# A change to a kernel

A Trainium2 kernel in raw Bass. Each change is traced through the code before it is run; then its result is given, and at the end why.

## The inputs

From the reference program:

~~~python
D_MODEL = 2048
BATCH = 1
SEQ = 512
DEPTH = 1
N_META = 16
CHUNK = 64
N_HEADS_A = 8
HEAD_DIM_K = 128
HEAD_DIM_V = 128
QK_DIM = N_HEADS_A * HEAD_DIM_K
V_DIM = N_HEADS_A * HEAD_DIM_V
CONV_K = 4
POOL_WINDOWS = (2, 4, 8, 16)
N_POOL_GROUPS = 4
POOL_GROUP_DIM = 256
POOL_DIM = N_POOL_GROUPS * POOL_GROUP_DIM
FFN_DIM = -(-(8 * D_MODEL) // (3 * 256)) * 256
RMS_EPS = 1e-6
L2_EPS = 1e-6
IN_SIZES = (QK_DIM, QK_DIM, V_DIM, V_DIM, N_HEADS_A, N_HEADS_A, POOL_DIM, D_MODEL, D_MODEL)
IN_DIM = QK_DIM * 2 + V_DIM * 2 + N_HEADS_A * 2 + POOL_DIM + D_MODEL * 2
kernel_name = 'hybrid_gated_deltanet_multiscale_pool_block'
_drawn_inputs = setup_inputs
def setup_inputs(seed: int = 0) -> dict:
    key = jax.random.key(seed)
    ks = jax.random.split(key, 20)
    f32 = jnp.float32
    nrm = lambda k, shape, scale: jax.random.normal(k, shape, f32) * scale
    gain = lambda k, shape: 1.0 + 0.02 * jax.random.normal(k, shape, f32)
    dt_init = jnp.exp(jax.random.uniform(ks[5], (DEPTH, N_HEADS_A), f32, np.log(1e-3), np.log(1e-1)))
    return {
        'x': nrm(ks[0], (BATCH, SEQ, D_MODEL), 1.0),
        'meta_tokens': nrm(ks[1], (N_META, D_MODEL), 1.0),
        'norm_mix_w': gain(ks[2], (DEPTH, D_MODEL)),
        'w_in': nrm(ks[3], (DEPTH, D_MODEL, IN_DIM), D_MODEL ** -0.5),
        'conv_w': nrm(ks[4], (DEPTH, CONV_K, 2 * QK_DIM + V_DIM), CONV_K ** -0.5),
        'a_log': jnp.log(jax.random.uniform(ks[6], (DEPTH, N_HEADS_A), f32, 1.0, 16.0)),
        'dt_bias': dt_init + jnp.log(-jnp.expm1(-dt_init)),
        'o_norm_w': gain(ks[7], (DEPTH, HEAD_DIM_V)),
        'w_proj_a': nrm(ks[8], (DEPTH, V_DIM, D_MODEL), V_DIM ** -0.5),
        'pool_w': nrm(ks[9], (DEPTH, N_POOL_GROUPS, POOL_GROUP_DIM, POOL_GROUP_DIM), POOL_GROUP_DIM ** -0.5),
        'pool_scale': gain(ks[10], (DEPTH, POOL_DIM)),
        'w_proj_b': nrm(ks[11], (DEPTH, POOL_DIM, D_MODEL), POOL_DIM ** -0.5),
        'w_out': nrm(ks[12], (DEPTH, D_MODEL, D_MODEL), D_MODEL ** -0.5),
        'norm_ffn_w': gain(ks[13], (DEPTH, D_MODEL)),
        'w_ffn_gate': nrm(ks[14], (DEPTH, D_MODEL, FFN_DIM), D_MODEL ** -0.5),
        'w_ffn_up': nrm(ks[15], (DEPTH, D_MODEL, FFN_DIM), D_MODEL ** -0.5),
        'w_ffn_down': nrm(ks[16], (DEPTH, FFN_DIM, D_MODEL), FFN_DIM ** -0.5),
        'norm_final_w': gain(ks[17], (D_MODEL,)),
    }
def setup_inputs(seed=0):
    import zlib
    import numpy as np
    out = dict(_drawn_inputs(seed))
    spreads = {}
    factors = {'norm_mix_w': 3.821,
     'o_norm_w': 27.66,
     'pool_scale': 22.708,
     'norm_ffn_w': 14.935,
     'norm_final_w': 7.997}
    for name, (base, spread) in spreads.items():
        noise = np.random.default_rng([zlib.crc32(name.encode()), seed]).standard_normal(out[name].shape)
        drawn = base * np.exp(spread * noise) if base else spread * noise
        out[name] = __import__('jax').numpy.asarray(drawn.astype(out[name].dtype))
    for name, factor in factors.items():
        out[name] = (out[name] * factor).astype(out[name].dtype)
    return out
~~~

## The kernel

This version passes the check below. Parts that the changes do not touch are left out, as marked.

~~~python
from contextlib import ExitStack
from dataclasses import dataclass
import numpy as np
import concourse.bass as bass
from concourse import mybir
from concourse.alu_op_type import AluOpType as ALU
F32 = mybir.dt.float32
F32R = mybir.dt.float32r
ACT = mybir.ActivationFunctionType
AX = mybir.AxisListType
P = 128
META = 16
# ... lines 13 to 15 left out
D = 2048
# ... lines 17 to 32 left out
UNIT = 256
BLOCK = 512
# ... lines 35 to 43 left out
TT = SEQ // P
CH = SEQ // P
GH = 4
# ... lines 47 to 61 left out
UNITS = 2 * PAIRS
STEADY = 4
A11, A12, S2, S1, S3, S4, A22 = range(7)
OUT_KAPPA, DN_KAPPA = (4, 4), (2, 4, 4, 4, 4, 4)
OUT_UNITS, DN_UNITS = 2 * len(OUT_KAPPA), 2 * len(DN_KAPPA)
ORDER = ("b11", "b21", "t2", "t1", "t3", "b22", "t4")
LAST_ORDER = ("b11", "b21", "t1", "t2", "b22", "t3", "t4")
H_11, H_12, H_22, H_21 = range(4)
READ = dict(b11=H_11, b21=H_11, t2=H_12, t1=H_22, t3=H_22, b22=H_12, t4=H_21)
# ... lines 71 to 73 left out
SQ_H, SQ_F = TT + 1, TT + 1 + 2 * TT
STORED0, GATE0, MG_STORED = FREE["gates_stored"] + 16 * N_GATES, 16 * N_MERGE, 32 * N_MERGE
@dataclass
class Rows:
# ... lines 78 to 87 left out
    def units(self):
        return 2 * len(self.kappa)
    def first_pair(self, b):
        return sum(self.kappa[:b])
    def order(self, m):
        return LAST_ORDER if m == self.units() - 1 else ORDER
    def count(self, m, what):
        return 7 * m + self.order(m).index(what) + 1
OUT = Rows(OUT_KAPPA, (2, 2), G_OUT, G_OUT, 0, 0, (0,) * 6, (16,) * (TT + 1) + (0, 0), 0, 0)
DN = Rows(DN_KAPPA, (6, 2), HL0 + 4 * UNITS, USED0 + 7 * UNITS, 4 * OUT_UNITS, 7 * OUT_UNITS,
          tuple(n + 16 * len(range(i, 4 * OUT_UNITS, 6)) for i, n in enumerate(OUT.raw_before)),
          tuple(n + 32 * len(OUT_KAPPA) for n in OUT.act_before), 16 * 4, 32 * N_MERGE)
SEMAPHORES = """
rows_landed ab_landed small_landed consts_built rows_turned vectors_ready vectors_more x_squared x_rms_a x_rms
x_diag x_turned x_weighted x_hi x_lo x_lo_v h_summed hi_ready lo_ready chunk_used a_done a_copied conv_step
conv_done qkv_ready ab_hi ab_lo ab_product ab_copied ab_done logits_copied ab_vec ab_act meta_staged meta_pe
meta_vec meta_act meta_pool staged qkv_turned gates_summed q_squared k_squared norms_a norms_summed
norms_ready q_eps_ready sums_copied g_differenced g_masked decay_exp decay_ready last_differenced decays_small
nbeg_ready beta_k_ready vb_ready kd_factor kd_ready kk_done kq_done nt_ready pt_ready s_products rhs_ready
qs_ready n_turned z_masked z_ready z_kept z_product mask_ready x_ready v_copied v_ready vx_product vn_product
vn_ready o_product ds_product o_ready state_ready o_squared o_sum o_mean o_rms o_scaled o_turned o_stored
# ... lines 109 to 115 stand in the diff
    ctx = ExitStack()
    with ctx:
        S = {n: ctx.enter_context(nc.semaphore(n)) for n in SEMAPHORES}
        landed = [ctx.enter_context(nc.semaphore(f"weights_landed{i}")) for i in range(SLOTS)]
# ... lines 120 to 123 left out
        h_dram = nc.dram_tensor("h_dram", [P, 4, 2, 2, BLOCK], F32).ap()
        mg_dram = nc.dram_tensor("mg_dram", [2, 7, N_MERGE, P, UNIT], F32).ap()
        act_dram = nc.dram_tensor("act_dram", [2, 7, PAIRS, P, UNIT], F32).ap()
        gates_dram = nc.dram_tensor("gates_dram", [2 * D, SEQ], F32).ap()
        top = [(nc.sbuf_base + 63) // 64 * 64]
        def place(name, shape, dtype=F32, at=None):
            size = int(np.prod(shape[1:])) * 4
            offset = top[0] if at is None else at
            if at is None:
                top[0] += (size + 63) // 64 * 64
            return nc.alloc_sbuf_tensor_at(name, shape, dtype, offset=offset)
        raw_base = top[0]
# ... lines 136 to 147 left out
        rms = place("rms", [P, 16])
# ... lines 149 to 167 left out
        hn_at = top[0]
# ... lines 169 to 246 left out
        s_at = hn_at + 64
# ... lines 248 to 264 left out
        t2s = [place(f"t2_{i}", [P, HEADS, P], at=a) for i, a in enumerate(two_at)]
        lo_2s = [place(f"lo_2_{i}", [P, HEADS, P], F32R, at=a) for i, a in enumerate(two_at)]
        hi_2s = [place(f"hi_2_{i}", [P, HEADS, P], F32R, at=a + 4096) for i, a in enumerate(two_at)]
# ... lines 268 to 278 left out
        act_hl = [place(f"act_hl{i}", [P, 2, 4, UNIT], F32R, at=hn_at + i * 8192) for i in range(7)]
        t3_buf = place("t3_buf", [P, 4, BLOCK], at=hn_at + 7 * 8192)
        hq = place("hq", [P, 4, 2, 2, BLOCK], at=hn_at + 4 * 16384)
        ring_at = [(whi_at, whi_at + 8192), (wlo_at, ext_at), (hn_at + 6 * 16384, hn_at + 6 * 16384 + 8192)]
        dn_hi = [place(f"dn_hi{i}", [P, 4, BLOCK], F32R, at=a[0]) for i, a in enumerate(ring_at)]
        dn_lo = [place(f"dn_lo{i}", [P, 4, BLOCK], F32R, at=a[1]) for i, a in enumerate(ring_at)]
# ... lines 285 to 291 stand in the diff
        PS = ctx.enter_context(nc.psum_tensor("psum", [P, 8, 512], F32))
        def bank(i, heads=GH):
            return PS[:, i, :].rearrange("p (h c) -> p h c", h=4)[:, 0:heads, :]
        def after(engine, name, count, before=0):
            if not (isinstance(count, int) and count <= 0):
                engine.wait_ge(S[name], before + count)
        def half_of(units, group):
            return HL0 + 4 * (units - 1) + group + 1
        BUFFERS = {"out": (out_raw, out_hi, out_lo, out_t1, out_t3, out_act, h),
                   "dn": (dn_raw, dn_hi, dn_lo, t1_buf, t3_buf, act_hl, hq)}
        def rows_buffers(st):
            return BUFFERS["out" if st is OUT else "dn"]
# ... lines 304 to 309 stand in the diff
            return slice(first, first + BLOCK)
        def rows_bank(st, m, what):
            if what in ("t1", "b22"):
                return 4
            return st.b_bank[min(m, 1)] if what == "b21" else (0, 6)[m % 2]
        def rows_source(st, m, what):
            raws, _, _, t1, t3, _, _ = rows_buffers(st)
            return {"b11": rows_block(st, m, 0)[0], "t2": rows_block(st, m, 1)[0], "b21": rows_block(st, m, 2)[0],
                    "b22": rows_block(st, m, 3)[0], "t1": t1, "t4": t1, "t3": t3}[what]
        HALVES = ((H_11, H_12), (H_21, H_22))
        def h_of(buf, t, q):
            return buf[:, HALVES[t // 2][q // 2], t % 2, q % 2, :]
        def zb_bank(i):
            return PS[:, 2 + i % 6, :]
        def turn_bank(u, q):
            return bank(q if TT < u < TT + 3 else 4 + q)
# ... lines 326 to 344 left out
        ssf = small[:, 112:112 + 4 * TT]
# ... lines 346 to 360 left out
        out_v = out[0].rearrange("(t p) d -> p t d", p=P)
# ... lines 362 to 374 left out
        def _(sp):
# ... lines 376 to 382 left out
            for name, count in FREE.items():
                sp.sem_inc(S[name], count)
            load_x(0, meta_tokens, META)
            load_x(1, x_v[:, 0, :], P)
            sp.dma_start(rows_a[:, :], conv_w[0].rearrange("j (m p) -> (j m) p", p=P)).then_inc(S["rows_landed"], 16)
            at = 0
            for v, n in ((norm_mix_w[0], KT), (norm_ffn_w[0], KT), (pool_scale[0], HEADS), (o_norm_w[0], 1)):
                sp.dma_start(rows_b[at:at + n, :], v.rearrange("(m p) -> m p", p=P)).then_inc(S["rows_landed"], 16)
# ... lines 391 to 438 left out
            def h_load(st, np_, places):
                for c in places:
                    t0, j = ((0, 0), (0, 1), (2, 1), (2, 0))[c]
                    dst = rows_buffers(st)[6][:, c, :, np_, :]
                    src = x_v[:, t0:t0 + 2, dn_cols(np_, j)] if st is OUT else h_dram[:, c, :, np_, :]
                    sp.dma_start(dst, src).then_inc(S[HQ_LANDED[np_]], 16)
            def rows_loads(st):
                for m in range(st.units()):
                    if st is OUT and m == 0:
                        sp.wait_ge(S["lo_ready"], st.group + st.count(m, "b11"))
                        rows_load(st, 1, 2)
                        sp.wait_ge(S["dn_t"], st.sums + 4)
                        sp.wait_ge(S["lo_ready"], st.group + st.count(m, "t2"))
# ... lines 452 to 456 left out
                        sp.wait_ge(S["lo_ready"], st.group + st.count(m, "b22"))
                        rows_load(st, 2, 1)
                        continue
                    if m + 1 < st.units():
                        sp.wait_ge(S["lo_ready"], st.group + st.count(m, "b11"))
                        rows_load(st, m + 1, 2)
                    reload = m % 2 == 1 and m + 1 < st.units()
                    def reload_act(q):
                        if reload:
                            b = (m + 1) // 2
                            sp.wait_ge(S["chunk_used"], st.used + 7 * m + q + 1)
# ... lines 468 to 471 left out
                    if m + 1 < st.units():
                        sp.wait_ge(S["dn_t"], st.sums + 4 * m + 4)
                        sp.wait_ge(S["lo_ready"], st.group + st.count(m, "t2"))
# ... lines 475 to 479 left out
                    if m + 2 < st.units():
                        sp.wait_ge(S["lo_ready"], st.group + st.count(m, "b22"))
# ... lines 482 to 485 left out
            sp.wait_ge(S["chunk_used"], G_MERGE)
# ... lines 487 to 501 left out
            sp.wait_ge(S["chunk_used"], G_OUT - 2)
            h_load(OUT, 0, (H_11, H_12, H_22, H_21))
            sp.wait_ge(S["chunk_used"], G_OUT)
# ... lines 505 to 511 left out
            def ffn_load(j, g):
                v = (fg_v, fu_v)[g]
                cols = slice(UNIT * j, UNIT * (j + 1)) if isinstance(j, int) else bass.ds(UNIT * j, UNIT)
                for half in range(2):
                    rows = slice(HEADS * half, HEADS * (half + 1))
                    sp.dma_start(fraw[g][:, rows, :], v[:, rows, cols]).then_inc(ffn_landed[g], 16)
            sp.wait_ge(S["dn_t"], 4 * OUT_UNITS)
            sp.wait_ge(S["lo_ready"], G_OUT + OUT.count(OUT_UNITS - 1, "b21"))
            sp.wait_ge(S["chunk_used"], G_OUT + OUT.count(OUT_UNITS - 1, "b11"))
            ffn_load(0, 0)
            for c, what, sem in ((H_11, "b21", "gates_stored"), (H_12, "b22", "gates_stored"), (H_22, "t3", "h_stored"),
                                 (H_21, "t4", "h_stored")):
                sp.wait_ge(S["dn_read"], OUT.count(OUT_UNITS - 1, what))
# ... lines 525 to 535 left out
            rows_load(DN, 0, 0)
            rows_load(DN, 0, 1)
            sp.wait_ge(S["lo_ready"], half_of(UNITS, 3))
            rows_load(DN, 0, 2)
            rows_load(DN, 0, 3)
            sp.wait_ge(S["comb_stored"], MG_STORED + 32 * DN_KAPPA[0])
            for q, what in enumerate(ORDER):
                sp.wait_ge(S["chunk_used"], USED0 + 7 * (UNITS - 1) + min(q // 2 + 1, 4))
                act_load(DN, 0, what)
            sp.wait_ge(S["chunk_used"], USED0 + 7 * UNITS - 2)
            h_load(DN, 0, (H_11, H_12))
            sp.wait_ge(S["chunk_used"], USED0 + 7 * UNITS - 1)
            h_load(DN, 0, (H_22, H_21))
            h_load(DN, 1, (H_11, H_12, H_22, H_21))
            sp.wait_ge(S["chunk_used"], USED0 + 7 * UNITS)
            rows_load(DN, 1, 0)
            rows_load(DN, 1, 1)
            rows_loads(DN)
            sp.wait_ge(S["comb_stored"], MG_STORED + 32 * PAIRS)
            sp.dma_start(scalew[:, :], norm_final_w.partition_broadcast(P)).then_inc(S["rows_landed"], 16)
# ... lines 556 to 563 stand in the diff
            built = [0]
            def const(ins):
                built[0] += 1
                ins.then_inc(S["consts_built"], 1)
                pool.wait_ge(S["consts_built"], built[0])
            const(pool.memset(ident[:], 0.0))
            const(pool.affine_select(out=ident[:], in_=ident[:], compare_op=ALU.not_equal, fill=1.0, base=0,
# ... lines 571 to 574 left out
            def rms_of(u, rows, total, ready, count):
                pool.wait_ge(S[ready], count)
                pool.tensor_scalar(rms_a[0:rows, u:u + 1], total, 1.0 / D, RMS_EPS, ALU.mult, ALU.add) \
                    .then_inc(S["x_rms_a"], 1)
                pool.wait_ge(S["x_rms_a"], u + 1)
                pool.tensor_tensor(rms[0:rows, u:u + 1], rms_a[0:rows, u:u + 1], minus_half[0:rows, 0:1], ALU.pow) \
                    .then_inc(S["x_rms"], 1)
            def lo_quads(u, ybuf, cols, n):
# ... lines 583 to 634 left out
            def stage(n, hf):
# ... lines 636 to 644 left out
                for b, t0 in ((7, QT), (8, K_T), (6, VT)):
                    pool.tensor_copy(B[b][:], qkv[:, t0 + h0:t0 + h0 + GH, tok]).then_inc(S["staged"], 1)
# ... lines 647 to 693 left out
            for i in range(HEADS):
# ... lines 695 to 697 left out
                for l in range(g + 1):
                    s = 1 << l
                    dst = win[l % 2]
# ... lines 701 to 707 left out
            with pool.Fori(0, N_MERGE) as u:
                for m in range(2):
                    pool.wait_ge(S["yb_gated"], FREE["yb_gated"] + 2 * u + m + 1)
                    after(pool, "comb_stored", 32 * u)
                    dst = mg[:, (M_A11, M_A12)[m]:(M_A21, M_A22)[m] + 1, :]
# ... lines 713 to 718 left out
            for t in range(TT):
                pool.wait_ge(S["f_mean"], t + 1)
                pool.tensor_tensor(rms[:, 9 + t:10 + t], rms_a[:, 9 + t:10 + t], minus_half[:, 0:1], ALU.pow) \
                    .then_inc(S["f_rms"], 1)
        @block.scalar
        def _(act):
            def split(g, g_static, whi=whi, wlo=wlo):
                s = slot(g_static)
                if isinstance(g, int):
                    act.wait_ge(landed[s], 16 * (g // SLOTS + 1))
                    if g >= SLOTS:
                        act.wait_ge(S["chunk_used"], g - (SLOTS - 1))
                else:
                    act.wait_ge(landed[s], 4 * (g - g_static % SLOTS) + 16)
                    act.wait_ge(S["chunk_used"], g - (SLOTS - 1))
                act.activation(whi[s][:], raw[s][:], ACT.Copy).then_inc(S["hi_ready"], 1)
            def square_tile(u):
                rows = META if u == 0 else P
                act.wait_ge(x_landed[u], 16)
                if u > 0:
                    act.wait_ge(S["x_squared"], u)
                act.activation(x_junk[0:rows, :], xt[u][0:rows, :], ACT.Square, accum_out=ssq[0:rows, u:u + 1]) \
                    .then_inc(S["x_squared"], 1)
            def hi_quads(u, ybuf, cols, n):
                for q in range(4):
                    act.wait_ge(S["x_weighted"], 4 * u + q + 1)
                    act.activation(hn_hi[:, 4 * q:4 * q + 4, cols], ybuf[q][:, :, 0:n], ACT.Copy).then_inc(S["x_hi"], 1)
# ... lines 746 to 870 left out
            def z_unit(u, beside):
                for c in range(4):
                    beside(c)
                    if c == 3:
# ... lines 875 to 878 left out
                        for m in range(2):
                            act.wait_ge(S["z_y"], FREE["z_y"] + 2 * u + m + 1)
                            act.activation(tile_of(o_hi, 2 * u + m), zy[:, m, :], ACT.Copy).then_inc(S["z_hi"], 1)
                    split(G_Z + 4 * u + c + 4, c, *((whi_m, wlo_m) if isinstance(u, int) else (whi, wlo)))
            def zb_tiles(c):
                for i in range(2 * c, 2 * c + 2):
                    act.wait_ge(S["zb_y"], i + 1)
                    act.activation(zb_hi[:, i, :], zb_y[i % 2], ACT.Copy).then_inc(S["zb_hi"], 1)
# ... lines 887 to 889 left out
            def rows_split(st, m, what):
                x, k = st.count(m, what) - 1, st.kappa[m // 2]
                if what in ("b11", "b21", "b22"):
                    _, sem, count = rows_block(st, m, ("b11", "", "b21", "b22").index(what))
                    act.wait_ge(sem, count)
                else:
                    act.wait_ge(S["dn_t"], st.sums + 4 * m + ("t1", "t3", "t2", "t4").index(what) + 1)
                if x >= 3:
                    act.wait_ge(S["chunk_used"], st.used + x - 2)
                elif st is OUT:
                    act.wait_ge(S["chunk_used"], (G_MERGE, G_OUT, G_OUT)[x])
                else:
                    act.wait_ge(S["chunk_used"], USED0 + 7 * (UNITS - 1) + (2, 5, 7)[x])
                act.activation(rows_buffers(st)[1][x % 3][:, 0:k, :], rows_source(st, m, what)[:, 0:k, :], ACT.Copy) \
                    .then_inc(S["hi_ready"], 1)
            def merge_act(u, splits=True):
                for c in range(4):
                    if c == 3:
# ... lines 908 to 915 left out
                        act.activation(mg_hi[:], mg[:, 0:7, :], ACT.Copy, scale=0.5).then_inc(S["merged_hi"], 1)
# ... lines 917 to 920 left out
                for hl, src in enumerate((mg_hi, mg_lo)):
                    dst = mg_dram[hl, :, u] if isinstance(u, int) else \
                        mg_dram[hl, :, bass.ds(u, 1)].rearrange("c o p t -> (c o) p t")
                    act.dma_start(dst.rearrange("c p t -> p c t"), src[:].bitcast(F32)).then_inc(S["comb_stored"], 16)
# ... lines 925 to 928 left out
            def square_h(t, part):
                before, count = ((7 * (OUT_UNITS - 1), 0) if part == 0 else
                                 (0, OUT.count(OUT_UNITS - 1, ("b22", "t4")[t // 2])))
                act.wait_ge(S["dn_read"], before + count)
                act.wait_ge(S["x_squared"], SQ_H + squared[0])
                first = 2 * (t // 2)
                act.activation(h_junk[:], h[:, first:first + 2, t % 2, part, :], ACT.Square,
                               accum_out=ssq[:, 5 + 2 * t + part:6 + 2 * t + part]).then_inc(S["x_squared"], 1)
# ... lines 937 to 946 left out
            def split_a(j, g):
                n = 2 * j + g
                act.wait_ge(ffn_landed[g], GATE0 + 32 * j + 32)
                if isinstance(n, int) and n == 0:
                    act.wait_ge(S["chunk_used"], USED0 - 1)
                else:
                    act.wait_ge(S["chunk_used"], USED0 + 7 * n - 5)
                act.activation(hi_a[:], fraw[g][:, :, 0:P], ACT.Copy).then_inc(S["hi_ready"], 1)
            def split_2(n):
                act.wait_ge(S["t_done"], 3 * (n + 1) - 1)
                after(act, "chunk_used", 7 * n - 4, USED0)
                act.activation(two(hi_2s, n)[:], two(t2s, n)[:], ACT.Copy).then_inc(S["hi_ready"], 1)
            def split_b(n):
                act.wait_ge(S["t_done"], 3 * (n + 1) - 2)
                if isinstance(n, int) and n == 0:
                    act.wait_ge(S["chunk_used"], USED0 - 1)
                else:
                    act.wait_ge(S["chunk_used"], USED0 + 7 * n - 2)
                act.activation(hi_b[:].rearrange("p (a k) n -> p a k n", a=2), t13[:], ACT.Copy).then_inc(S["hi_ready"], 1)
            def split_c(n, g):
                act.wait_ge(S["t_done"], 3 * (n + 1) - 0)
                if isinstance(n, int) and n == 0:
                    act.wait_ge(S["chunk_used"], USED0 - 1)
                else:
                    act.wait_ge(S["chunk_used"], USED0 + 7 * n)
                act.activation(hi_c[:], fraw[g][:, :, P:UNIT], ACT.Copy).then_inc(S["hi_ready"], 1)
            def evict_p1(n, g):
                act.wait_ge(S["chunk_used"], USED0 + 7 * n + 1)
                after(act, "c_done", 3 * n - 1)
                act.activation(e0[:], PS[:, 3 * g, 0:UNIT], ACT.Copy).then_inc(S["evicted"], 1)
            def evict_u2(n, g):
                act.wait_ge(S["chunk_used"], USED0 + 7 * n + 3)
                after(act, "c_done", 3 * n)
                act.activation(e1[:], PS[:, 3 * g, 0:UNIT], ACT.Copy).then_inc(S["evicted"], 1)
            def evict_q5(n, g):
                act.wait_ge(S["chunk_used"], USED0 + 7 * n + 4)
                act.wait_ge(S["c_done"], 3 * n + 1)
                act.activation(e0[:], PS[:, 3 * g + 2, 0:UNIT], ACT.Copy).then_inc(S["evicted"], 1)
# ... lines 985 to 996 left out
            def silu(j):
                act.wait_ge(S["c_done"], 3 * (2 * j + 1) - 0)
                act.activation(sg[:, 0:3, :], sg[:, 0:3, :], ACT.Silu).then_inc(S["silu"], 1)
                act.wait_ge(S["chunk_used"], USED0 + 14 * j + 7)
                after(act, "comb_sum", 4 * j)
                act.activation(sg[:, C_21, :], PS[:, 0, 0:UNIT], ACT.Silu).then_inc(S["silu"], 1)
            def comb_high(j):
                act.wait_ge(S["comb_sum"], 4 * j + 4)
                act.wait_ge(S["comb_stored"], MG_STORED + 32 * j)
                act.activation(comb_hi[:], comb[:], ACT.Copy).then_inc(S["comb_hi"], 1)
            def comb_store(j):
# ... lines 1008 to 1010 left out
                for hl, src in enumerate((comb_hi, comb_lo)):
                    dst = act_dram[hl, :, pair] if isinstance(j, int) else \
                        act_dram[hl, :, pair].rearrange("c o p t -> (c o) p t")
                    act.dma_start(dst.rearrange("c p t -> p c t"), src[:].bitcast(F32)).then_inc(S["comb_stored"], 16)
# ... lines 1015 to 1030 left out
            for n, (c, t, kh) in enumerate(A_PIECES[0:4]):
                act.wait_ge(S["x_weighted"], 4 * (TT + 1 + t) + 2 * kh + 2)
                act.activation(s_piece(s_hi, c, t), y_piece(t, kh), ACT.Copy).then_inc(S["x_hi"], 1)
            for t in range(2, TT):
                square_h(t, 1)
            def s_high(c, source, count):
                act.wait_ge(S["s_sum"], count)
                act.activation(s_hi[c][:], source, ACT.Copy).then_inc(S["x_hi"], 1)
            def first_unit_act():
# ... lines 1040 to 1043 left out
                for c, t, kh in A_PIECES[4:6]:
                    act.activation(s_piece(s_hi, c, t), y_piece(t, kh), ACT.Copy).then_inc(S["x_hi"], 1)
# ... lines 1046 to 1056 left out
            pair_act(PAIRS - 1, False, True)
            last = PAIRS - 1
            for q, what in enumerate(ORDER):
                rows_split(DN, 0, what)
                if q == 2:
# ... lines 1062 to 1081 stand in the diff
                s = slot(g_static)
                dve.wait_ge(S["hi_ready"], g + 1)
                dve.tensor_tensor(wlo[s][:], raw[s][:], whi[s][:].bitcast(F32), ALU.subtract).then_inc(S["lo_ready"], 1)
            def diagonal(u, rows=P):
                dve.wait_ge(S["x_rms"], u + 1)
                dve.tensor_scalar(diag[u][0:rows, 0:rows], ident[0:rows, 0:rows], rms[0:rows, u:u + 1], None,
                                  ALU.mult).then_inc(S["x_diag"], 1)
            def weight_quads(u, ybuf, w, cols, n):
                for q in range(4):
# ... lines 1091 to 1093 left out
                    dve.tensor_tensor(ybuf[q][:, :, 0:n], bank(4 + q)[:, :, 0:n],
                                      w[:, 4 * q:4 * q + 4].unsqueeze(2).broadcast_to([P, 4, n]), ALU.mult) \
                        .then_inc(S["x_weighted"], 1)
                for q in range(2, 4):
                    dve.wait_ge(S["x_hi"], 4 * u + q + 1)
                    dve.tensor_tensor(hn_lo[:, 4 * q:4 * q + 4, cols], ybuf[q][:, :, 0:n],
                                      hn_hi[:, 4 * q:4 * q + 4, cols].bitcast(F32), ALU.subtract) \
# ... lines 1101 to 1162 left out
            def meta_dve():
                count = [0]
                def meta(ins):
                    count[0] += 1
                    ins.then_inc(S["meta_vec"], 1)
                    dve.wait_ge(S["meta_vec"], count[0])
# ... lines 1169 to 1212 left out
            def gdn_dve(n, hf):
# ... lines 1214 to 1235 left out
                dve.tensor_tensor(B[6][:], bank(2), heads_of(bh), ALU.mult).then_inc(S["vb_ready"], 1)
# ... lines 1237 to 1243 left out
                dve.tensor_tensor(B[5][:], bank(1), heads_of(ged_k), ALU.mult).then_inc(S["kd_ready"], 1)
# ... lines 1245 to 1247 left out
                dve.tensor_tensor(B[10][:], bank(2), B[9][:], ALU.mult).then_inc(S["nt_ready"], 1)
                dve.wait_ge(S["kq_done"], v + 1)
                dve.tensor_tensor(B[4][:], bank(3), B[9][:], ALU.mult).then_inc(S["pt_ready"], 1)
# ... lines 1251 to 1261 left out
                dve.tensor_tensor(XB[0][:], bank(0), mask_buf[0][:], ALU.mult).then_inc(S["x_ready"], 1)
# ... lines 1263 to 1341 left out
            def rows_sum(st, m, what):
                k, (t1, t3) = st.kappa[m // 2], (b[:, 0:st.kappa[m // 2], :] for b in rows_buffers(st)[3:5])
                b11, b12, b21, b22 = (rows_block(st, m, i) for i in range(4))
# ... lines 1345 to 1375 left out
            def rows_read(st, m, q):
                what = st.order(m)[q]
                dst = rows_buffers(st)[6][:, READ[what], :, m % 2, :]
                first = rows_bank(st, m, what)
                dve.wait_ge(S["chunk_used"], st.used + 7 * m + q + 1)
                dve.wait_ge(S[HQ_LANDED[m % 2]], st.hq_before + 16 * 4)
                if 7 * m + q > 0:
                    dve.wait_ge(S["dn_read"], st.read + 7 * m + q)
                dve.tensor_tensor(dst, dst, PS[:, first:first + 2, :], ALU.subtract if what in ("t2", "t3") else ALU.add) \
                    .then_inc(S["dn_read"], 1)
# ... lines 1386 to 1449 left out
            def sum_of_h(t):
                dve.wait_ge(S["x_squared"], SQ_H + TT + t + 1)
                dve.tensor_reduce(rms_a[:, TT + 1 + t:TT + 2 + t], ssq[:, 5 + 2 * t:7 + 2 * t], AX.X, ALU.add) \
                    .then_inc(S["h_summed"], 1)
            def t_pair(j, g):
# ... lines 1455 to 1458 left out
                else:
                    dve.wait_ge(S["chunk_used"], USED0 + 7 * n - 2)
# ... lines 1461 to 1535 left out
            def c_11(j, g):
# ... lines 1537 to 1539 left out
                dve.wait_ge(S["chunk_used"], USED0 + 7 * n + 2)
                dve.wait_ge(S["evicted"], 3 * n + 1)
                dve.tensor_tensor((sg, comb)[g][:, C_11, :], e0[:], PS[:, 3 * g + 1, 0:UNIT], ALU.add).then_inc(S["c_done"], 1)
# ... lines 1543 to 1560 left out
            def up_products(j):
                dve.wait_ge(S["silu"], 2 * (j + 1) - 1)
                dve.wait_ge(S["c_done"], 6 * j + 6)
                dve.tensor_tensor(comb[:, 0:3, :], comb[:, 0:3, :], sg[:, 0:3, :], ALU.mult).then_inc(S["ay_done"], 1)
                dve.wait_ge(S["silu"], 2 * (j + 1) - 0)
                dve.wait_ge(S["chunk_used"], USED0 + 14 * j + 14)
                dve.tensor_tensor(sg[:, C_21, :], sg[:, C_21, :], PS[:, 3, 0:UNIT], ALU.mult).then_inc(S["ay_done"], 1)
                dve.wait_ge(S["ay_done"], 2 * (j + 1) - 1)
                dve.wait_ge(S["ay_done"], 2 * (j + 1) - 0)
# ... lines 1570 to 1578 left out
            def unit_dve(j, g, last=False, begun=False, begin=lambda: None, beside=lambda: None):
                n = 2 * j + g
                dst = (sg, comb)[g]
# ... lines 1582 to 1589 left out
                dve.wait_ge(S["chunk_used"], USED0 + 7 * n + 5)
                dve.wait_ge(S["evicted"], 3 * n + 3)
                dve.tensor_tensor(dst[:, C_22, :], e0[:], PS[:, 3 * g, 0:UNIT], ALU.subtract).then_inc(S["c_done"], 1)
# ... lines 1593 to 1595 left out
                dve.wait_ge(S["chunk_used"], USED0 + 7 * n + 6)
                dve.wait_ge(S["evicted"], 3 * n + 2)
                dve.tensor_tensor(dst[:, C_12, :], PS[:, 3 * g + 2, 0:UNIT], e1[:], ALU.subtract).then_inc(S["c_done"], 1)
# ... lines 1599 to 1605 left out
                    unit_dve(j, 0, begin=lambda: up_products(j - 1), beside=lambda: comb_low(j - 1))
                unit_dve(j, 1, last)
            pair_dve(0, True)
            for j in range(1, STEADY // 2):
                pair_dve(j)
# ... lines 1611 to 1638 stand in the diff
                pe.wait_ge(S["x_diag"], u + 1)
                for q in range(4):
                    if u not in (0, TT + 1):
                        pe.wait_ge(S["x_weighted"], 4 * u + q - 3)
                    for i in range(4):
# ... lines 1644 to 1652 left out
            def first_unit(g, halves, outs, done, last_tiles, beside=lambda c: None, between=lambda: None):
                for i in range(2):
# ... lines 1655 to 1657 left out
                    for c in range(4):
# ... lines 1659 to 1671 left out
                        if i == 1:
                            ins.then_inc(S["chunk_used"], 1)
                        else:
                            beside(c)
            def chunk_products(g, g_static, j, n_chunks, moving, outs, done, freed):
                s = slot(g_static)
                pe.wait_ge(S["lo_ready"], g + 1)
                for m in range(2):
                    if j == 0:
                        freed(m)
                    for k in range(4):
# ... lines 1683 to 1686 left out
                        for i, (lhs, mv) in enumerate(((w[0], hi), (w[0], lo), (w[1], hi))):
# ... lines 1688 to 1693 left out
                            if end and m == 1:
                                ins.then_inc(S["chunk_used"], 1)
# ... lines 1696 to 1700 left out
            pe.wait_ge(S["rows_landed"], 80)
# ... lines 1702 to 1779 left out
            def gdn_pe(n, hf):
# ... lines 1781 to 1796 left out
                pe.matmul(PS[:, 4, 8:16], upper[:, P - 1:P].broadcast_to([P, P]), gcur[hf], start=True, stop=True).then_inc(S["gates_summed"], 1)
# ... lines 1798 to 1912 left out
            def rows_products(st, beside=lambda m, q: None):
                _, his, los, _, _, acts, _ = rows_buffers(st)
                for m in range(st.units()):
                    k = st.kappa[m // 2]
# ... lines 1917 to 1925 stand in the diff
                            pe.wait_ge(S["dn_read"], st.read + st.count(m - back, last_of))
                        elif st is OUT:
                            if m == 1:
                                pe.wait_ge(S["yb_gated"], FREE["yb_gated"] + 2 * N_MERGE)
                            elif what == "t1":
                                pe.wait_ge(S["ya_gated"], FREE["ya_gated"] + 2 * N_MERGE)
                        elif m == 1:
                            if what == "b11":
                                pe.wait_ge(S["dn_read"], st.read + st.count(0, "b21"))
                            else:
                                pe.wait_ge(S["ay_done"], 2 * PAIRS)
                        elif what == "b11":
                            pe.wait_ge(S["silu"], 2 * PAIRS)
                        elif what == "t1":
                            pe.wait_ge(S["c_done"], 3 * UNITS)
                        for t in range(2):
                            out = PS[:, base + t, :]
                            for i in range(k):
                                a_hi, a_lo = (acts[c][:, hl, i, P * t:P * (t + 1)] for hl in range(2))
                                w_hi, w_lo = his[x % 3][:, i, :], los[x % 3][:, i, :]
# ... lines 1946 to 1952 stand in the diff
            def turn_h(tiles):
                for t in tiles:
                    turn_quads(TT + 1 + t, lambda k: h_of(h, t, k // 4)[:, P * (k % 4):P * (k % 4 + 1)], P)
            rows_products(OUT, lambda m, q: turn_h(range(2)) if m == OUT_UNITS - 1 and q == 5 else None)
            S_DONE = {A11: ("x_lo", 3), A12: ("x_lo", 4), S2: ("x_lo_v", 1), S1: ("x_lo_v", 2), S3: ("x_lo_v", 3),
                      S4: ("x_lo_v", 4), A22: ("x_lo_v", 5)}
            def product(c, w_hi, w_lo, k0, out, start, stop, first=False):
# ... lines 1960 to 1966 left out
                ins.then_inc(S["chunk_used"], 1)
            def unit_pe(j, g, first=False, beside=lambda: None):
# ... lines 1969 to 1977 left out
                pe.wait_ge(S["evicted"], 3 * (n + 1) - 2)
# ... lines 1979 to 1982 left out
                pe.wait_ge(S["evicted"], 3 * (n + 1) - 1)
                product(S3, hi_b, lo_b, HEADS, a, False, False, first)
                pe.wait_ge(S["lo_ready"], half_of(n + 1, 3))
                pe.wait_ge(S["evicted"], 3 * (n + 1) - 0)
                product(S4, hi_c, lo_c, HEADS, c, False, True, first)
                pe.wait_ge(S["c_done"], 3 * (n + 1) - 1)
# ... lines 1989 to 2013 left out
~~~

## The check

Each version is built for the chip and then run in the instruction-level simulator with its race detector on. The run must end, and the outputs must be finite and agree with the reference within bounds. A version can fail by a data race, a semaphore race, a deadlock, NaN or inf, wrong values, a read of memory that it has not written, or a refusal by the build. The simulator fills memory that was never written with NaN and refuses most reads of bytes that still belong to an earlier tile.

## Change 1, to the kernel above

~~~diff
--- before.py
+++ after.py
@@ -109,7 +109,7 @@
 gate_done gate_freed gates_stored p_done p_copied window_step pooled_ready z_done z_silu z_y z_hi z_lo zb_done
 zb_y zb_hi zb_lo ya_done yb_done ya_gated yb_gated merged_sum mg_sum merged_hi merged_lo xr_landed h_stored
 s_sum comb_sum comb_hi comb_lo comb_stored dn_t dn_read f_summed f_mean f_rms f_scaled out_stored t_done
-evicted c_done silu ay_done hq_landed
+evicted c_done silu ay_done hq_landed f_weighed f_copied dn_last
 """.split()
 def hybrid_block(nc, x, meta_tokens, norm_mix_w, w_in, conv_w, a_log, dt_bias, o_norm_w, w_proj_a, pool_w,
                  pool_scale, w_proj_b, w_out, norm_ffn_w, w_ffn_gate, w_ffn_up, w_ffn_down, norm_final_w, out):
@@ -285,7 +285,7 @@
         t1_buf = place("t1_buf", [P, 4, BLOCK], at=ext_at + 8192)
         dn_raw_at = (raw_base, raw_base + 8192, after_s, after_s + 8192, wlo_at + 8192, mixer_consts_at)
         dn_raw = [place(f"dn_raw{i}", [P, 4, BLOCK], at=a) for i, a in enumerate(dn_raw_at)]
-        ot = [place(f"ot{i}", [P, D], at=s_at + i * 8192) for i in range(TT)]
+        ot = place("ot", [P, TT, 2, 2, BLOCK], at=s_at)
         scalew = place("scalew", [P, D], at=after_s + 16384)
         f_junk = place("f_junk", [P, BLOCK], at=after_s + 16384 + 8192)
         assert top[0] <= nc.sbuf_usable_end, (top[0], nc.sbuf_usable_end)
@@ -304,6 +304,7 @@
         def rows_block(st, m, i):
             x = 4 * m + i
             return rows_buffers(st)[0][x % 6], dn_landed[x % 6], st.raw_before[x % 6] + 16 * (x // 6 + 1)
+        LAST_BANK = 0
         HQ_LANDED = ("xr_landed", "hq_landed")
         def dn_cols(np_, j):
             first = BLOCK * np_ + 2 * BLOCK * j
@@ -556,8 +557,9 @@
             for t in range(TT):
                 for i in range(2):
                     cols = slice(D // 2 * i, D // 2 * (i + 1))
+                    sp.wait_ge(S["f_copied"], t + 1)
                     sp.wait_ge(S["f_scaled"], 2 * t + i + 1)
-                    sp.dma_start(out_v[:, t, cols], ot[t][:, cols]).then_inc(S["out_stored"], 16)
+                    sp.dma_start(out_v[:, t, cols], ot[:, t, i].rearrange("p a n -> p (a n)")).then_inc(S["out_stored"], 16)
             sp.wait_ge(S["out_stored"], 16 * 2 * TT)
         @block.gpsimd
         def _(pool):
@@ -1062,20 +1064,34 @@
                     comb_high(last)
                 if q == 3:
                     comb_store(last)
+            squares = iter(range(4 * TT))
+            def square_f(t, place_, a, read):
+                n, col = next(squares), 4 * t + 2 * a + place_ % 2
+                act.wait_ge(S["dn_read"], DN.read + 7 * (DN_UNITS - 2 + a) + read)
+                if n > 0:
+                    act.wait_ge(S["x_squared"], SQ_F + n)
+                act.activation(f_junk[:], hq[:, place_, t % 2, a, :], ACT.Square,
+                               accum_out=ssf[:, col:col + 1]).then_inc(S["x_squared"], 1)
+            def scale_f(t):
+                act.wait_ge(S["f_weighed"], 2 * (1 - t // 2) + 2)
+                act.wait_ge(S["f_rms"], t + 1)
+                act.activation(ot[:, t, :, 0, :], ot[:, t, :, 0, :], ACT.Copy, scale=rms[:, 9 + t:10 + t]) \
+                    .then_inc(S["f_copied"], 1)
             for m in range(1, DN_UNITS):
                 for what in DN.order(m):
+                    if m == DN_UNITS - 1 and what in ("t3", "t4"):
+                        for place_ in ((H_11, H_12) if what == "t3" else (H_21, H_22)):
+                            for t in ((0, 1) if what == "t3" else (2, 3)):
+                                square_f(t, place_, 0, 7)
                     rows_split(DN, m, what)
-            n = 0
-            for m in (DN_UNITS - 2, DN_UNITS - 1):
-                for t0, place_, read in ((0, H_11, 2), (0, H_12, 5), (2, H_22, 6), (2, H_21, 7)):
-                    act.wait_ge(S["dn_read"], DN.read + 7 * m + (7 if m == DN_UNITS - 2 else read))
-                    for i in range(2):
-                        if n > 0:
-                            act.wait_ge(S["x_squared"], SQ_F + n)
-                        col = 4 * (t0 + i) + 2 * (m % 2) + place_ % 2
-                        act.activation(f_junk[:], hq[:, place_, i, m % 2, :], ACT.Square,
-                                       accum_out=ssf[:, col:col + 1]).then_inc(S["x_squared"], 1)
-                        n += 1
+            for t, place_, read in ((0, H_11, 2), (1, H_11, 2), (0, H_12, 5), (1, H_12, 5)):
+                square_f(t, place_, 1, read)
+            scale_f(0)
+            scale_f(1)
+            for t, place_, read in ((2, H_22, 6), (3, H_22, 6), (2, H_21, 8), (3, H_21, 9)):
+                square_f(t, place_, 1, read)
+            scale_f(2)
+            scale_f(3)
         @block.vector
         def _(dve):
             def split(g, g_static, whi=whi, wlo=wlo):
@@ -1611,28 +1627,56 @@
             with dve.Fori(STEADY // 2, PAIRS - 1) as j:
                 pair_dve(j)
             pair_dve(PAIRS - 1, False, True)
+            def weigh_f(place_):
+                t, i = (0, place_) if place_ in (H_11, H_12) else (2, H_21 - place_)
+                dve.wait_ge(S["rows_landed"], 96)
+                dve.wait_ge(S["dn_read"], DN.read + 7 * (DN_UNITS - 1))
+                dve.tensor_tensor(ot[:, t:t + 2, i, 0, :], hq[:, place_, :, 0, :],
+                                  scalew[:, 2 * BLOCK * i:2 * BLOCK * i + BLOCK].unsqueeze(1).broadcast_to([P, 2, BLOCK]),
+                                  ALU.mult).then_inc(S["f_weighed"], 1)
             def beside_down(m, q):
                 if m == 0 and q == 3:
                     comb_low(PAIRS - 1)
+                if m == DN_UNITS - 1 and q >= 5:
+                    weigh_f((H_21, H_22)[q - 5])
             rows_begin(DN)
             up_products(PAIRS - 1)
             rows_dve(DN, beside_down)
-            for q in range(4, 7):
-                rows_read(DN, DN_UNITS - 1, q)
-            dve.wait_ge(S["rows_landed"], 96)
-            for t in range(TT):
+            def mean_f(t):
                 dve.wait_ge(S["x_squared"], SQ_F + 8 + 4 * (t // 2) + (3 + t % 2))
                 dve.tensor_reduce(rms_s[:, t:t + 1], ssf[:, 4 * t:4 * t + 4], AX.X, ALU.add).then_inc(S["f_summed"], 1)
                 dve.wait_ge(S["f_summed"], t + 1)
                 dve.tensor_scalar(rms_a[:, 9 + t:10 + t], rms_s[:, t:t + 1], 1.0 / D, RMS_EPS, ALU.mult, ALU.add) \
                     .then_inc(S["f_mean"], 1)
+            def scale_f(t):
                 dve.wait_ge(S["f_rms"], t + 1)
                 for i in range(2):
-                    place_ = HALVES[t // 2][i]
-                    cols = slice(D // 2 * i, D // 2 * (i + 1))
-                    dve.scalar_tensor_tensor(ot[t][:, cols].rearrange("p (a n) -> p a n", a=2), hq[:, place_, t % 2, :, :],
-                                             rms[:, 9 + t:10 + t], scalew[:, cols].rearrange("p (a n) -> p a n", a=2),
-                                             ALU.mult, ALU.mult).then_inc(S["f_scaled"], 1)
+                    cols = slice(2 * BLOCK * i + BLOCK, 2 * BLOCK * (i + 1))
+                    dve.scalar_tensor_tensor(ot[:, t, i, 1, :], hq[:, HALVES[t // 2][i], t % 2, 1, :], rms[:, 9 + t:10 + t],
+                                             scalew[:, cols], ALU.mult, ALU.mult).then_inc(S["f_scaled"], 1)
+            def last_read(bank, t, used, read):
+                dst = hq[:, H_21, t, 1, :]
+                dve.wait_ge(S["chunk_used"], DN.used + 7 * (DN_UNITS - 1) + used)
+                dve.wait_ge(S["dn_read"], DN.read + 7 * (DN_UNITS - 1) + read)
+                return dve.tensor_tensor(dst, dst, PS[:, bank + t, :], ALU.add)
+            rows_read(DN, DN_UNITS - 1, 4)
+            weigh_f(H_11)
+            weigh_f(H_12)
+            mean_f(0)
+            mean_f(1)
+            scale_f(0)
+            scale_f(1)
+            rows_read(DN, DN_UNITS - 1, 5)
+            chain = rows_bank(DN, DN_UNITS - 1, "t3")
+            last_read(chain, 0, 6, 6).then_inc(S["dn_last"], 1)
+            last_read(chain, 1, 6, 6).then_inc(S["dn_last"], 1)
+            for t in range(2):
+                dve.wait_ge(S["dn_last"], 1 + t)
+                last_read(LAST_BANK, t, 7 + t, 6 + t + (t > 0)).then_inc(S["dn_read"], 1)
+            mean_f(2)
+            mean_f(3)
+            scale_f(2)
+            scale_f(3)
         @block.tensor
         def _(pe):
             def turn_quads(u, src, rows):
@@ -1917,9 +1961,14 @@
                     for q, what in enumerate(st.order(m)):
                         x, c, base = 7 * m + q, COMBO[what], rows_bank(st, m, what)
                         start = BANK_FREE[what] is None
+                        at_end = st is DN and m == st.units() - 1
+                        if at_end and what == "t4":
+                            start, base = True, LAST_BANK
                         pe.wait_ge(S["lo_ready"], st.group + x + 1)
                         pe.wait_ge(act_landed[c], st.act_before[c] + 32 * (m // 2 + 1))
-                        if not start:
+                        if at_end and what == "t4":
+                            pe.wait_ge(S["dn_read"], st.read + st.count(m - 1, "t4"))
+                        elif not start:
                             pe.wait_ge(S["dn_read"], st.read + st.count(m, BANK_FREE[what]))
                         elif m >= 2 or m == 1 and what == "t1" or m == 1 and what == "b21" and st is OUT:
                             back, last_of = {"b11": (2, "t4"), "b21": (1, "b21"), "t1": (1, "b22")}[what]
@@ -1946,7 +1995,9 @@
                                 pe.matmul(out, a_hi, w_hi, start=start and i == 0, stop=False, skip_group_check=True)
                                 pe.matmul(out, a_hi, w_lo, start=False, stop=False, skip_group_check=True)
                                 ins = pe.matmul(out, a_lo, w_hi, start=False, skip_group_check=True,
-                                                stop=i == k - 1 and what in ("b21", "b22", "t4"))
+                                                stop=i == k - 1 and (what in ("b21", "b22", "t4") or at_end and what == "t3"))
+                            if at_end and what == "t4" and t == 0:
+                                ins.then_inc(S["chunk_used"], 1)
                         ins.then_inc(S["chunk_used"], 1)
                         beside(m, q)
             BANK_FREE = {"b11": None, "t2": "b11", "t3": "t2", "t4": "t3", "b21": None, "t1": None, "b22": "t1"}
~~~

### Trace

**1. Hunks in order, without judgement.**
- Three new semaphores: `f_weighed`, `f_copied`, `dn_last`.
- `ot` becomes one tile `[P, TT, 2, 2, BLOCK]` at `s_at`, still 32768 bytes per partition.
- `LAST_BANK = 0` is new.
- sp's stores also wait for `f_copied` and take `ot[:, t, i]`.
- ScalarE: `square_f` runs the squares in a new order; `scale_f` scales column block a=0 in place.
- VectorE: `weigh_f` (a=0 times weight), `mean_f`, `scale_f` (a=1), and `last_read`, which splits the final H_21 read into four.
- TensorE: in the last DN unit `t4` goes to banks 0 and 1 with `start` True and a changed wait; `t3` gets `stop`; `t4` increments `chunk_used` once per t.

**2. The last unit's banks.** `DN_UNITS` = 12, so the last m is 11, with `LAST_ORDER` b11, b21, t1, t2, b22, t3, t4. For odd m, `(0, 6)[m % 2]` puts b11, t2 and t3 in banks 6 and 7. b21 is in 2 and 3, t1 and b22 in 4 and 5. Banks 0 and 1 last held m=10's chain. Is that chain read before the new t4 starts? The new wait is `st.read + st.count(m - 1, "t4")` = DN.read + 77, which is every read of m=10. Closed. t=0 and t=1 are different banks, so a VectorE read of bank 0 while TensorE fills bank 1 does not meet the same-bank rule of the Trainium skill's PSUM page.

**3. Is the arithmetic of the split kept?** Before, t4 accumulated onto b11+t2+t3 in banks 6 and 7, and H_21 took the sum. Now H_21 takes `PS[:, chain + t]` after t3 and then `PS[:, LAST_BANK + t]`, both with `ALU.add`. The sum is the same. With `start` True on i=0 for each t, each bank's bits are cleared before its own group only.

**4. `chunk_used`.** Before t4 the count is DN.used + 77 + 6 = 83. t4 at t=0 increments its own last matmul to 84, and the later `ins.then_inc` falls on the t=1 matmul, giving 85. `last_read` waits with used = 6, 6, 7, 8, that is 83, 83, 84, 85. All can be met.

**5. `weigh_f` and its counts.** It waits for `DN.read + 7 * (DN_UNITS - 1)` = +77, all of m=10, and reads `hq[:, place_, :, 0, :]`, the half that m=10 completed. Calls come as H_21, H_22, H_11, H_12. `scale_f(t)` on ScalarE waits `2 * (1 - t // 2) + 2`: 4 for t=0 and 1, 2 for t=2 and 3. These match the call order. `HALVES` gives i=0 for H_21 and i=1 for H_22, as `H_21 - place_` does.

**6. Where does `ot` lie?** `s_at = hn_at + 64`, and `act_hl[i]` is at `hn_at + i * 8192`. So `ot[:, 2:4]` overlays `act_hl[2]` and `act_hl[3]`. `weigh_f(H_21)` runs beside m=11, q=5. The loads `min(q // 2 + 1, 4)` suggest that t2 and t1 use indices 2 and 3. t2 is q=3 of `LAST_ORDER`. At q=5 the ring reuse in `rows_split` proves only `chunk_used` ≥ used + x − 2 = +80, which is t1 done, not t2. Whether VectorE has already read t2 by then depends on `rows_dve`, which is left out, as is `COMBO`. This is a possible race, not a proven one.

**7. The squares.** The first eight are the a=0 pieces, n = 0 to 7. Then come H_11 t0, H_11 t1, H_12 t0, H_12 t1 (counts 9 to 12). `mean_f(0)` waits SQ_F+11 and `mean_f(1)` SQ_F+12, which match. For t=2 and 3 the counts are 15 and 16, the H_21 squares in that order. The a=1 squares of t=0 and 1 wait for `dn_read` +77+2 and +77+5, and `rows_read(DN, DN_UNITS - 1, 4)` supplies the 5 before `mean_f(0)`. No cycle in this part.

**8. `dn_read` at the tail.** In m=11 each `rows_read` increments once, and `rows_read(q)` waits for 77+q before it runs. After q=0 to 5 the count is DN.read + 77 + 6 = 83. The two chain reads increment `dn_last`, not `dn_read`, and wait for `read` = 6: met.

Now the loop `last_read(LAST_BANK, t, 7 + t, 6 + t + (t > 0))`:
- t=0: read = 6, wait 83, met. `dn_last` ≥ 1, met. It increments `dn_read` to 84, relative 7.
- t=1: read = 6 + 1 + 1 = 8, wait 85. The count is 84.

Who else could add the missing one? The only printed increments of `dn_read` are in `rows_read` and in this loop. The missing increment is that of the t=1 read itself, which stands behind the wait on the same VectorE queue. An unseen additional increment would have let `rows_read`'s serial waits and the old squares' `read` values (6 for t3, 7 for t4) pass a read early, so the old numbering argues against one. The wait is never met.

**9. ScalarE's side of the same counts.** `(2, H_21, 8)` waits DN.read + 77 + 8 = 85 and `(3, H_21, 9)` waits 86. With one increment per t the highest total is 85, relative 8. Even if the VectorE wait were passed, the t=3 square would ask for 9 and never start. Then `x_squared` stops below SQ_F+16, `mean_f(3)` does not run, `f_copied` and `f_scaled` stay short, and sp's stores of the later tiles wait. This is a second independent stall.

**10. Remaining places.** sp waits for `f_copied` t+1 and `f_scaled` 2t+i+1, which match the issue order. `ot[:, t, i]` is a contiguous 1024 columns and corresponds to `cols`. Operands are legal: `scalar_tensor_tensor` reads SBUF only, and each `last_read` has one PSUM input.

**11. Weighing.** The overlay of `weigh_f` on `act_hl` may be a race, but rests on unseen lines. The wait for `dn_read` relative 8, with only 7 increments before it, cannot be met on any schedule, and ScalarE's 9 exceeds the final total as well. The forecast is that VectorE stops at the second read of `LAST_BANK` and the run does not end.

Verdict before the run: it deadlocks (chance of passing: 4 in 100).

### Result

The version failed with a data race.

~~~text
RaceCondition: Single-core race (core 0)
WRITE(ot_249) without proper synchronization with prior op READ(act_hl2_229) which is PE instruction #16677, but this WRITE is only synchronized with PE instructions through #16675.
Prior Instruction I-12229 :  PE Matmult out=[dt.float32@psum_set+3072:[[4096, 128], [1, 512]]] in=[dt.float32r@dn_lo2_241_set:[[2048, 128], [1, 512]], dt.float32r@act_hl2_229_set:[[2048, 128], [1, 128]]] start_tensor_calc=False stop_tensor_calc=False tile_size=(128, 128) tile_position=(0, 0) 
Current Instruction I-5745 : DVE TensorTensor wait:S[dn_read]>=105 out=[dt.float32@ot_249_set+4096:[[8192, 128], [2048, 2], [1, 512]]] in=[dt.float32@hq_235_set+6144:[[8192, 128], [1024, 2], [1, 512]], dt.float32@scalew_250_set:[[2048, 128], [0, 2], [1, 512]]] op=AluOpType.mult  update:S[f_weighed]++1
~~~

## Trying a fix

Step 6 found it: `weigh_f(H_21)` writes `ot` at +4096, over `act_hl2`, while t2's matmul #16677 reads it. #16675 likely ends t1, count +80; `weigh_f` needs t2's +81. Steps 8 and 9 found the tail's `dn_read` one too high; that needs mending too.

~~~diff
--- before.py
+++ after.py
@@ -1089,5 +1089,5 @@
             scale_f(0)
             scale_f(1)
-            for t, place_, read in ((2, H_22, 6), (3, H_22, 6), (2, H_21, 8), (3, H_21, 9)):
+            for t, place_, read in ((2, H_22, 6), (3, H_22, 6), (2, H_21, 7), (3, H_21, 8)):
                 square_f(t, place_, 1, read)
             scale_f(2)
@@ -1632,4 +1632,5 @@
                 dve.wait_ge(S["rows_landed"], 96)
                 dve.wait_ge(S["dn_read"], DN.read + 7 * (DN_UNITS - 1))
+                dve.wait_ge(S["chunk_used"], DN.used + DN.count(DN_UNITS - 1, "t2"))
                 dve.tensor_tensor(ot[:, t:t + 2, i, 0, :], hq[:, place_, :, 0, :],
                                   scalew[:, 2 * BLOCK * i:2 * BLOCK * i + BLOCK].unsqueeze(1).broadcast_to([P, 2, BLOCK]),
@@ -1673,5 +1674,5 @@
             for t in range(2):
                 dve.wait_ge(S["dn_last"], 1 + t)
-                last_read(LAST_BANK, t, 7 + t, 6 + t + (t > 0)).then_inc(S["dn_read"], 1)
+                last_read(LAST_BANK, t, 7 + t, 6 + t).then_inc(S["dn_read"], 1)
             mean_f(2)
             mean_f(3)
~~~

At +81 all of b11, b21, t1 and t2 have finished, so the overlaid tiles are free. The lo part of t2 is likely issued before q=5, so the new wait should be satisfiable. The tail's `dn_read` then runs 6, 7, 8, matching both VectorE and ScalarE. The main risks are left-out placement of `beside` and what `f_junk`, now used earlier, overlays. Passing is likely. Chance of passing: 80 in 100.

The patched version passed the check.

The run confirms the three hunks together; none was tested alone, and the patched version was not run on a chip. The `chunk_used` wait orders `weigh_f` after t2 and cures the race; the corrected `dn_read` counts cure the hang. `weigh_f(H_21)` gives up its overlap with t2; the later calls stand behind waits at least as high. That t2 is the reader can be read from the message: PSUM offset 3072 is bank 6, and of the last unit's products in that bank only b11 and t2 use `dn_lo2`, since `x % 3` is 2 for q=0 and q=3; b11 comes before t1, which the write is already ordered after. Where `beside` is called was a guess at left-out lines.

## Why change 1 failed

The rule is in the message: a write over bytes that another engine reads needs a wait that covers that read. The Trainium skill's overview also calls unsynchronised access by two engines a real hazard, so a chip could read wrong values too.

In the kernel before change 1, `ot` was written only after the reads `range(4, 7)`, the last of which waits for t4.

The second fault, found by count in steps 8 and 9, has its own rule: a wait may ask only for increments that can come before it. One standing behind the wait on the same queue cannot.

The trace in hindsight. Step 6 found the overlay and the +80 bound but left it "a possible race", and step 11 ranked the hang above it. The removed loop `for q in range(4, 7)` shows that `rows_dve` read q 0 to 3 of the last unit, which suggests that the reads trail by three: at q=5 the last is then q=2, whose `rows_read` waits for +80. With `weigh_f`'s two waits also blind to unit 11, nothing printed orders the write after t2.

Step 6's guess from `min(q // 2 + 1, 4)` agrees with `S2` and `S1` at indices 2 and 3, but on weak ground: that expression counts `chunk_used`, not which `act_hl` a product uses. The better pointer was `S2` at index 2.

Steps 8 and 9 hold by count: the t=1 read waits for 28 + 85 = 113 when 112 is reached, and ScalarE's 9 asks for 114. No run shows this hang, because the race is met first. The patched version has neither: its read waits for `6 + t`, and its squares for 7 and 8.

To carry over. When a write into a reused region is moved earlier, beside work still running, compute the byte overlap and the highest completion count that the writing engine's waits prove, directly or through another engine's waits. Compare that with the last reader's count before ranking a later stall first.
